# A change to a kernel

A Trainium2 kernel in raw Bass. Each change is traced through the code before it is run; then its result is given, and at the end why.

## The inputs

From the reference program:

~~~python
D_MODEL = 2048
BATCH = 1
SEQ = 512
DEPTH = 1
CHUNK = 64
N_MIXERS = 2
EPS = 1e-6
SSM_EXPAND = 2
D_INNER = SSM_EXPAND * D_MODEL
SSM_HEADDIM = 64
SSM_HEADS = D_INNER // SSM_HEADDIM
SSM_GROUPS = 8
SSM_HEADS_PER_GROUP = SSM_HEADS // SSM_GROUPS
SSM_STATE = 128
SSM_CONV = 4
SSD_CHUNK = CHUNK
CONV_DIM = D_INNER + 2 * SSM_GROUPS * SSM_STATE
SSM_IN = D_INNER + CONV_DIM + SSM_HEADS
DT_MIN = 1e-3
DT_MAX = 1e-1
POOL_EXPAND = 2
D_POOL = POOL_EXPAND * D_MODEL
POOL_WINDOWS = (2, 4, 8, 16)
POOL_GROUPS = len(POOL_WINDOWS)
POOL_GROUP_DIM = D_POOL // POOL_GROUPS
D_MIX = D_MODEL
D_RNN = D_MIX // 2
RNN_BLOCKS = 16
RNN_BLOCK = D_RNN // RNN_BLOCKS
CONV_WIDTH = 4
LRU_C = 8.0
MLA_HEADS = 8
QK_NOPE = 128
QK_ROPE = 64
V_HEAD = 128
D_ATT = MLA_HEADS * V_HEAD
Q_LORA = 512
KV_LORA = 512
ROPE_THETA = 10000.0
Q_BLOCK = 128
IN_SPLITS = (D_RNN, D_RNN, Q_LORA, KV_LORA, QK_ROPE, D_ATT)
D_IN = D_RNN + D_RNN + Q_LORA + KV_LORA + QK_ROPE + D_ATT
ADA_SCALE = 0.5
def setup_inputs(seed=0):
    out = dict(first_inputs(seed))
    for name, value in second_inputs(seed + 1).items():
        if name != "x":
            out[name + "_2"] = value
    return out
def setup_inputs(seed=0):
    import zlib
    import numpy as np
    out = dict(_drawn_inputs(seed))
    spreads = {}
    factors = {'ssm_conv_b': 5.634,
     'b_ada_2': 5.668,
     'conv_b_2': 8.0,
     'b_rg_a_2': 200.0,
     'b_rg_x_2': 64.0,
     'q_a_norm_2': 8.0,
     'w_uq_2': 3.723,
     'kv_a_norm_2': 8.0,
     'q_norm_nope_2': 8.0,
     'q_norm_rope_2': 8.0,
     'k_norm_nope_2': 8.0,
     'k_norm_rope_2': 8.0,
     'w_rg_a_2': 2.772}
    for name, (base, spread) in spreads.items():
        noise = np.random.default_rng([zlib.crc32(name.encode()), seed]).standard_normal(out[name].shape)
        drawn = base * np.exp(spread * noise) if base else spread * noise
        out[name] = __import__('jax').numpy.asarray(drawn.astype(out[name].dtype))
    for name, factor in factors.items():
        out[name] = (out[name] * factor).astype(out[name].dtype)
    return out
~~~

## The kernel

This version passes the check below. Parts that the changes do not touch are left out, as marked.

~~~python
from contextlib import ExitStack
import numpy as np
import concourse.bass as bass
from concourse import mybir
F32 = mybir.dt.float32
F32R = mybir.dt.float32r
I32 = mybir.dt.int32
ALU = mybir.AluOpType
ACT = mybir.ActivationFunctionType
AX_X = mybir.AxisListType.X
P = 128
SEQ = 512
NT = SEQ // P
D = 2048
KB = D // P
EPS = 1e-6
D_INNER = 4096
GROUPS = 8
HPG = 8
# ... lines 20 to 26 left out
Q = P
NQ = SEQ // Q
RING = 4
UKT = 4
UCOL = 256
UNIT = UKT * UCOL
UPP = KB // UKT
PANELS = 5
GU = PANELS * UPP
KR_UNITS = KB // UKT
# ... lines 37 to 39 left out
ROW_LN, ROW_QA, ROW_KVA = 96, 112, 116
ROW_NORM = 224
# ... lines 42 to 45 left out
RNN_BLOCKS = 8
ATT_HEADS = 8
NOPE, ROPE, VH = 128, 64, 128
QH = NOPE + ROPE
PAIRS = ATT_HEADS // 2
LORA_KB = 4
COL_QKV, COL_KR, COL_GA = 2048, 3072, 3136
LRU_C = 8.0
SM_SCALE = float(QH) ** -0.5
SERIES_TO = 0.25
NEG = -1.0e30
TKT, TCOL = 2, 512
OUT1_UPP = D_INNER // P // TKT
Y_HALF = D_INNER // P // 2
Y_LAST = (D_INNER // P - GB) // 2
OUT2_UPP = KB // TKT
OUT_PANELS = D // TCOL
U_OUT1 = GROUPS * GU
L_OUT1 = GROUPS * (GU // RING + 2)
AHEAD = 2
# ... lines 66 to 74 stand in the diff
    return L_OUT1 + (unit - U_OUT1) // RING + (unit > U_OUT1)
LRU_STEPS = 18
PAIR_STEPS = 21
# ... lines 78 to 88 left out
class Steps:
    def __init__(self, eng, sem):
        self.eng, self.sem, self.n, self.base = eng, sem, 0, 0
    def done(self, instruction):
        instruction.then_inc(self.sem, 1)
        self.n += 1
    def wait(self, behind=0):
        self.eng.wait_ge(self.sem, self.base + (self.n - behind))
    def enter(self, g, per):
        self.base = (g - 1) * per
        self.first = self.n
    def leave(self, times, per):
        assert self.n - self.first == per, (self.n - self.first, per)
        self.n = self.first + times * per
        self.base = 0
def columns(ap, start, size):
    return ap[:, bass.ds(start, size)]
def build_program(nc, x, ln_g, final_g, ssm_w_in, ssm_conv_w, ssm_conv_b, ssm_dt_bias, ssm_a_log, ssm_d,
# ... lines 107 to 110 left out
    with ctx:
        sem_names = {}
        def sem(name):
            assert name not in sem_names
            sem_names[name] = ctx.enter_context(nc.semaphore(name))
            return sem_names[name]
        def sb(name, shape, dt=F32, scope=ctx):
            return scope.enter_context(nc.sbuf_tensor(name, shape, dt))
        cs_rows = nc.dram_tensor("cs_rows", (HEADS, SEQ), F32).ap()
# ... lines 120 to 122 left out
        ps = ctx.enter_context(nc.psum_tensor("ps", [P, 8, 512], F32))
        w_raw = sb("w_raw", [P, RING, UNIT])
        w_hi = sb("w_hi", [P, RING, UNIT], F32R)
        w_lo = sb("w_lo", [P, RING, UNIT], F32R)
        ident = sb("ident", [P, P])
        ones = sb("ones", [P, P])
        cols = sb("cols", [P, 4 * P])
        ysq = sb("ysq", [P, SEQ])
        small = sb("small", [P, 64])
        yrs, x1ss, x1rs = small[:, 0:4], small[:, 4:8], small[:, 8:12]
        rsq, rskv, krs = small[:, 12:16], small[:, 16:20], small[:, 20:24]
# ... lines 134 to 184 left out
        yt = sb("yt", [P, GB, SEQ], F32, scope_g)
        scope_g.close()
        scope1.close()
# ... lines 188 to 193 stand in the diff
        y_in = sb("y_in", [P, 2, 2, SEQ], F32, scope_o)
        y_parts += [[sb(f"y_{what}{i}", [P, Y_HALF, SEQ], F32R, scope_o) for what in ("hi", "lo")]
                    for i in range(1, 2)]
        x1p = sb("x1p", [P, NT, TCOL], F32, scope_o)
        scope_o.close()
        def y_block(b, low):
            return y_parts[b // Y_HALF][low][:, b % Y_HALF, :]
# ... lines 201 to 207 stand in the diff
        h_lo = sb("h_lo", [P, KB, SEQ], F32R, scope_f)
        lt = [sb(f"lt{i}", [P, SEQ], F32, scope_f) for i in range(6)]
        wblk = sb("wblk", [P, 2, P], F32, scope_f)
        lc = sb("lc", [P, 8], F32, scope_f)
# ... lines 212 to 218 stand in the diff
        prob = sb("prob", [P, 2, SEQ], F32, scope_a)
        pt = sb("pt", [P, NT, SEQ], F32, scope_a)
        qt = sb("qt", [P, 2, SEQ], F32, scope_a)
        kt = sb("kt", [P, 2, SEQ], F32, scope_a)
        qpt = sb("qpt", [P, SEQ], F32, scope_a)
        kpt = sb("kpt", [P, SEQ], F32, scope_a)
# ... lines 225 to 236 stand in the diff
        scope_z = ExitStack()
        y2_hi = sb("y2_hi", [P, KB, SEQ], F32R, scope_z)
# ... lines 239 to 241 left out
        scope_z.close()
        scope2.close()
        scope_e = ExitStack()
        x1t = sb("x1t", [P, NT, D], F32, scope_e)
        xh = sb("xh", [P, NT, D], F32, scope_e)
        scope_e.close()
        scope_e2 = ExitStack()
        sb("under_gate", [P, RNN_BLOCKS * SEQ], F32, scope_e2)
# ... lines 250 to 274 left out
        raw_landed = [sem(f"raw_landed{s}") for s in range(RING)]
        hi_ready = sem("hi_ready")
        lo_ready = sem("lo_ready")
        unit_used = sem("unit_used")
# ... lines 279 to 350 left out
        f_bank_freed = sem("f_bank_freed")
# ... lines 352 to 360 left out
        rnn_done = sem("rnn_done")
        gains_landed = sem("gains_landed")
        mask_ready = sem("mask_ready")
# ... lines 364 to 371 stand in the diff
        c_hi_ready = sem("c_hi_ready")
        c_lo_ready = sem("c_lo_ready")
# ... lines 374 to 409 left out
        def unit_ap(ring, slot, cols_=UCOL):
            return ring[:, slot, 0:UKT * cols_].rearrange("p (k n) -> p k n", k=UKT)
# ... lines 412 to 422 left out
        def _(sp):
# ... lines 424 to 448 left out
            def body(g, prev, cur):
                if not cur:
                    return
                for u in range(GU):
# ... lines 453 to 456 left out
                    src = w_in_rows[:, kq * UKT:(kq + 1) * UKT, :]
# ... lines 458 to 467 left out
                    if prev or u >= RING:
                        sp.wait_ge(lo_ready, wait)
                    for to, rows_, at, n in loads:
                        sp.dma_start(to, rows_[:, :, bass.ds(at, n)]).then_inc(raw_landed[s], 16)
# ... lines 472 to 483 left out
            def load(unit, slot, view, src):
                sp.wait_ge(lo_ready, unit)
                sp.dma_start(view, src).then_inc(raw_landed[slot], 16)
# ... lines 487 to 489 left out
            def out1_units(i, us):
                at = i * TCOL
                for u in us:
                    if i == 0 and u < RING:
                        sp.wait_ge(lo_ready, U_OUT1 + u - RING + 1)
                        for k in range(TKT):
                            sp.dma_start(tok_view(w_raw, u)[:, k, :], w_rows[:, u * TKT + k, 0:TCOL]
                                         ).then_inc(raw_landed[u], 16)
# ... lines 498 to 543 left out
            def load_panel(i, unit, col):
                at = col if isinstance(col, int) else sp.snap(col)
                for u in range(UPP):
                    n = unit + u - RING + 1
                    load(n if isinstance(n, int) else sp.snap(n), u % RING, unit_ap(w_raw, u % RING),
                         w2_rows[:, u * UKT:(u + 1) * UKT, bass.ds(at, UCOL)])
            load_panel(0, U_RNN, 0)
            sp.wait_ge(unit_used, U_RNN - OUT1_UPP // 2)
# ... lines 552 to 560 left out
            sp.wait_ge(xh_ready, NT * OUT_PANELS - 2)
            sp.dma_start(gate_in[:], ada_part[:, 2 * D:]).then_inc(ada_in_landed, 16)
            with sp.Fori(1, RNN_PANELS) as i:
# ... lines 564 to 574 stand in the diff
                for u in range(4):
                    cols_, rows_ = (2 * QH, uq_rows) if u < 2 else (TCOL, ukv_rows)
                    n = sp.snap(i * 4 + (U_PAIR + u - RING + 1))
                    at = sp.snap(i * cols_)
                    load(n, u, tok_view(w_raw, u, cols_),
                         rows_[:, u % 2 * TKT:(u % 2 + 1) * TKT, bass.ds(at, cols_)])
            w_rows = w_out_2[0].rearrange("(k p) n -> p k n", p=P)
            def out2_units(i, us):
                fixed = isinstance(i, int)
                at = i * TCOL if fixed else sp.snap(i * TCOL)
                for u in us:
                    n = i * OUT2_UPP + (U_OUT2 + u - RING + 1)
                    load(n if fixed else sp.snap(n), u % RING, tok_view(w_raw, u % RING),
                         w_rows[:, u * TKT:(u + 1) * TKT, bass.ds(at, TCOL)])
            def out2_rest(i):
# ... lines 590 to 593 left out
                sp.dma_start(xo[:], x1_tok[:, :, bass.ds(at, TCOL)]).then_inc(xo_landed, 16)
                out2_units(i, range(RING, OUT2_UPP))
            out2_units(0, range(RING))
            sp.wait_ge(unit_used, U_OUT2)
# ... lines 598 to 604 left out
        def _(pool):
# ... lines 606 to 627 left out
            def load_cs(g, c):
                src = cs_rows[bass.ds(g * HPG, HPG), c * Q:(c + 1) * Q]
                pool.dma_start(csb[:, c % 2, :, :], src.partition_broadcast(P)).then_inc(csb_landed[c % 2], 16)
# ... lines 631 to 635 left out
            def body(g, prev, cur):
# ... lines 637 to 645 left out
                if prev:
                    pool.wait_ge(yt_ready, gp * NQ + NQ)
                    pool.dma_start(y_rows[bass.ds(gp * GB * P, GB * P), :].rearrange("(b p) n -> p b n", p=P),
# ... lines 649 to 657 left out
            walk(pool, body)
            pool.wait_ge(h_lo_ready, KB)
            pool.wait_ge(x1_free, 16 * (OUT_PANELS + 1))
            st.done(nc.gpsimd.memset(wblk[:], 0.0))
            st.wait()
            pool.sem_inc(gates_free, 1)
            with pool.Fori(0, RNN_BLOCKS) as j:
                pool.wait_ge(gates_free, j + 1)
                for kind, w in enumerate((w_rg_a_2, w_rg_x_2)):
                    for h in range(2):
# ... lines 668 to 673 stand in the diff
                pool.dma_start(gain_c[:, k:k + 1], gain[0].rearrange("(c o) -> c o", o=1)).then_inc(gains_landed, 16)
            for k, gain in enumerate((q_norm_rope_2, k_norm_rope_2)):
                pool.dma_start(gain_b[:, k * ROPE:(k + 1) * ROPE], gain[0].partition_broadcast(P)
# ... lines 677 to 683 left out
            with pool.Fori(0, PAIRS) as g:
                st.enter(g + 1, 6)
# ... lines 686 to 696 left out
                lo_, hi_ = (q_tok[:, :, :, NOPE + k * ROPE // 2:NOPE + (k + 1) * ROPE // 2] for k in range(2))
# ... lines 698 to 706 left out
        def _(act):
            act.wait_ge(rows_zeroed, 1)
            for at, gain in ((ROW_LN, ln_g[0]), (ROW_CONV_W[0], ssm_conv_w[0, 0]), (ROW_CONV_W[1], ssm_conv_w[0, 1]),
                             (ROW_QA, q_a_norm_2[0]), (ROW_KVA, kv_a_norm_2[0])):
                src = gain.rearrange("(b c) -> b c", c=P)
                act.dma_start(vrows[at:at + src.shape[0], 0, :], src).then_inc(gain_rows_landed, 16)
# ... lines 713 to 726 left out
            def hi(g, u):
# ... lines 728 to 731 left out
                act.wait_ge(raw_landed[s], (g * 7 + 7 * ahead + 2 + n // RING + n // (3 * UPP)) * 16)
                if not fixed or g or u >= RING:
                    act.wait_ge(unit_used, g * GU + u - RING + 1)
                nc.scalar.activation(w_hi[:, s, :], w_raw[:, s, :], ACT.Copy).then_inc(hi_ready, 1)
            act.wait_ge(cols_ready, 1)
            for kb in range(KB):
# ... lines 738 to 744 left out
                nc.scalar.activation(hn_hi[:, kb, :], ps[:, 2 + kb % X_BANKS, :], ACT.Copy,
                                     scale=cols[:, ROW_LN + kb:ROW_LN + kb + 1]).then_inc(hn_hi_ready, 1)
            act.wait_ge(consts_made, 2)
            def dt_hi():
                act.wait_ge(dt_landed, 16 * 4)
                nc.scalar.activation(dt_w[:, :, 0, :], dt_raw[:], ACT.Copy).then_inc(dt_w_ready, 1)
# ... lines 751 to 758 left out
            def take_raw(g, j):
                act.wait_ge(unit_used, g * GU + (j + 1) * UPP)
# ... lines 761 to 765 left out
            def conv_tap(g, j):
                first = isinstance(g, int) and g == 0
# ... lines 768 to 774 left out
                for b in range(2):
                    dst = bct[:, b, :] if j == 0 else xst[:, 2 * j - 2 + b, :]
                    ins = nc.scalar.activation(dst, xraw[:, 2 * j + b, 3:3 + SEQ], ACT.Identity,
                                               bias=gconv[:, 4, 2 * j + b:2 * j + b + 1],
                                               scale=gconv[:, 3, 2 * j + b:2 * j + b + 1])
                ins.then_inc(tap_ready, 1)
            def conv_tanh(g, j):
# ... lines 782 to 786 left out
                src = bct[:, :, :] if j == 0 else xst[:, 2 * j - 2:2 * j, :]
# ... lines 788 to 839 left out
            def split_hi(unit, slot, landed):
                act.wait_ge(raw_landed[slot], landed * 16)
                act.wait_ge(unit_used, unit - RING + 1)
                nc.scalar.activation(w_hi[:, slot, :], w_raw[:, slot, :], ACT.Copy).then_inc(hi_ready, 1)
# ... lines 844 to 846 left out
            def y_hi(j):
                for b in (2 * j, 2 * j + 1):
                    if b % 2 == 0:
                        act.wait_ge(y_in_landed[j % 2], 16 * (j // 2 + 1))
                    if b == 0:
                        act.wait_ge(unit_used, U_OUT1)
                    nc.scalar.activation(y_block(b, 0), y_in[:, j % 2, b % 2, :], ACT.Copy,
                                         scale=cols[:, ROW_NORM + b:ROW_NORM + b + 1]).then_inc(y_hi_ready, 1)
            walk(act, body)
            act.wait_ge(yt_ready, GROUPS * NQ)
            for j in range(Y_HALF // 2, Y_HALF):
                if j == Y_HALF // 2 + 1:
                    nc.scalar.activation(gz[:], yt[:], ACT.Square).then_inc(y_squared, 1)
# ... lines 860 to 913 left out
            for kb in range(KB + 1):
                if kb < KB:
# ... lines 916 to 918 left out
                    nc.scalar.activation(h_mod[:, kb % 4, :], ps[:, 4 + kb % 4, :], ACT.Identity,
                                         bias=shc[:, kb:kb + 1], scale=scc[:, kb:kb + 1]).then_inc(h_mod_ready, 1)
# ... lines 921 to 929 left out
            for u in range(UPP):
                if u == UPP - 1:
                    for n in range(2):
                        if n:
                            act.wait_ge(unit_used, U_RNN + UPP)
                        else:
                            act.wait_ge(f_bank_done, 1)
                        nc.scalar.activation(xr[:, n, :], ps[:, n, :], ACT.Copy).then_inc(f_bank_freed, 1)
                split_hi(U_RNN + RING + u, u, landed_before(U_RNN) + 2)
            def late_tables():
                act.wait_ge(tables_asked, 1)
                nc.scalar.activation(le[1][:], le[1][:], ACT.Exp, scale=-1.0).then_inc(tables_ready, 1)
                act.wait_ge(tables_asked, 2)
# ... lines 943 to 951 stand in the diff
                                                 ).then_inc(f_bank_freed, 1)
                            act.wait_ge(unit_used, i * UPP + (unit + UPP))
                            nc.scalar.activation(dst[:, bass.ds(i * 2 + 1, 1), :], ps[:, 1:2, :], ACT.Copy
                                                 ).then_inc(f_bank_freed, 1)
# ... lines 956 to 962 stand in the diff
                        if u == 1:
                            act.wait_ge(gates_summed, i + (lru + 1))
                            nc.scalar.activation(lt[1][:], ps[:, 4, :], ACT.Tanh, bias=lc[:, 5:6], scale=0.5)
                            nc.scalar.activation(lt[2][:], ps[:, 5, :], ACT.Tanh, bias=lc[:, 6:7], scale=0.5
                                                 ).then_inc(gates_free, 1)
                            nc.scalar.activation(lt[3][:], gr[:, bass.ds(j, 1), :].rearrange("p o n -> p (o n)"),
                                                 ACT.Tanh, scale=0.5).then_inc(gates_ready, 1)
                        if u == 2:
                            act.wait_ge(logs_ready, i + (lru + 1))
                            nc.scalar.activation(lt[0][:], lt[1][:], ACT.Exp)
# ... lines 973 to 992 stand in the diff
            act.wait_ge(latent_rms_ready, 1)
            def pair(g, prev, cur):
                gp = g - 1
                for k in range(8):
                    if cur and k in (1, 3):
                        to, n, r = (q_tok, 2 * QH, rsq) if k == 1 else (kv_tok, TCOL, rskv)
                        act.wait_ge(unit_used, g * 4 + (U_PAIR + k + 1))
                        for t in range(NT):
                            ins = nc.scalar.activation(to[:, t, :, :].rearrange("p h n -> p (h n)"), ps[:, t, 0:n],
                                                       ACT.Copy, scale=r[:, t:t + 1])
                        ins.then_inc(q_read if k == 1 else kv_read, 1)
                    if cur and k < 4:
                        split_hi(g * 4 + (U_PAIR + RING + k), k, g + (landed_before(U_PAIR) + 2))
# ... lines 1006 to 1017 left out
                    if cur and k == 2:
                        act.wait_ge(q_read, g + 1)
                        nc.scalar.activation(sqt[:], q_tok[:], ACT.Square).then_inc(sq_ready, 1)
# ... lines 1021 to 1028 left out
                if cur:
                    act.wait_ge(pair_turned, g + 1)
                    nc.scalar.activation(qt[:], ps[:, 0:2, :], ACT.Copy, scale=gain_c[:, 0:1])
                    nc.scalar.activation(kt[:], ps[:, 2:4, :], ACT.Copy, scale=gain_c[:, 1:2]).then_inc(qk_ready, 1)
                    act.wait_ge(pe_turned, g + 2)
                    nc.scalar.activation(qpt[:], ps[:, 4, :], ACT.Copy).then_inc(qk_ready, 1)
# ... lines 1035 to 1039 left out
            act.wait_ge(unit_used, U_OUT2)
            for b in range(KB):
                src = xr[:, b, :] if b < 8 else ga[:, b - 8, :]
                nc.scalar.activation(y2_hi[:, b, :], src, ACT.Copy).then_inc(y2_hi_ready, 1)
            def out2_panel(i, last):
# ... lines 1045 to 1054 left out
                act.dma_start(out_tok[:, :, bass.ds(i * TCOL, TCOL)], oo[:]).then_inc(out_stored, 16)
# ... lines 1056 to 1060 left out
        def _(dve):
# ... lines 1062 to 1075 left out
            nc.vector.tensor_copy(cols[:, 0:P], ps[:, 7, 0:P]).then_inc(cols_ready, 1)
# ... lines 1077 to 1094 left out
            def lo(g, u):
                s = u % RING
                dve.wait_ge(hi_ready, g * GU + u + 1)
                nc.vector.tensor_tensor(w_lo[:, s, :], w_raw[:, s, :], w_hi[:, s, :].bitcast(F32),
                                        ALU.subtract).then_inc(lo_ready, 1)
            for kb in range(KB):
                if kb % UKT == 0:
                    lo(0, kb // UKT)
                if kb == 2 * UKT:
                    dve.wait_ge(cols_turned, 2)
                    nc.vector.tensor_copy(cols[:, P:], ps[:, 6, P:]).then_inc(cols_ready, 1)
# ... lines 1106 to 1131 left out
            def softplus():
# ... lines 1133 to 1151 left out
                for t in range(NT):
                    last = nc.vector.scalar_tensor_tensor(adt[:, t, :], alog_b[:], -1.0, prep[:, t, :],
# ... lines 1154 to 1171 left out
            def ada_rows(g, k):
# ... lines 1173 to 1180 left out
                ins = nc.vector.scalar_tensor_tensor(ada_acc[:], ada_raw[:, k % 2, :], silu_c[:, k:k + 1],
# ... lines 1182 to 1215 left out
            def chunk_prepare(gp, c):
# ... lines 1217 to 1222 left out
                for r in range(HPG):
                    ins = nc.vector.tensor_scalar(seg[:, r, :], csb[:, s, r, :], cs[:, r:r + 1], 0.0,
# ... lines 1225 to 1259 left out
            def chunk_skip(gp, c):
# ... lines 1261 to 1263 left out
                for b in range(GB):
                    ins = nc.vector.scalar_tensor_tensor(
# ... lines 1266 to 1328 left out
            def split_lo(unit, slot):
                dve.wait_ge(hi_ready, unit + 1)
                nc.vector.tensor_tensor(w_lo[:, slot, :], w_raw[:, slot, :], w_hi[:, slot, :].bitcast(F32),
                                        ALU.subtract).then_inc(lo_ready, 1)
# ... lines 1333 to 1341 left out
            def mean_eps(out_, in_, n, eps=EPS):
                return nc.vector.tensor_scalar(out_, in_, 1.0 / n, eps, ALU.mult, ALU.add)
# ... lines 1344 to 1383 left out
            def x1_sum(i):
                dve.wait_ge(x1g_squared, i * NT + NT)
                for k, s_ in enumerate((x1ss, x1gs)):
                    part = x1_part[:, k, :]
                    if i == 0:
                        ins = nc.vector.tensor_copy(s_, part)
                    else:
                        ins = nc.vector.tensor_tensor(s_, s_, part, ALU.add)
# ... lines 1392 to 1417 left out
            dve.sem_inc(f_bank_freed, 2)
# ... lines 1419 to 1432 left out
            def scale_x1(c, t):
# ... lines 1434 to 1436 left out
                src = x1t[:, t, at] if c < OUT_PANELS - 1 else xh[:, t, at]
                nc.vector.tensor_scalar(xh[:, t, at], src, x1rr[:, t:t + 1], None, ALU.mult).then_inc(xh_ready, 1)
            for t in range(2):
                scale_x1(0, t)
            for kb in range(KB):
# ... lines 1442 to 1447 left out
                nc.vector.tensor_tensor(h_lo[:, kb, :], h_mod[:, kb % 4, :], h_hi[:, kb, :].bitcast(F32),
                                        ALU.subtract).then_inc(h_lo_ready, 1)
# ... lines 1450 to 1499 left out
            for part in TURN:
                st.wait()
                st.done(nc.vector.scalar_tensor_tensor(ra[0][:], ra[1][:], -part, ra[0][:], ALU.mult, ALU.add))
# ... lines 1503 to 1507 left out
            st.done(nc.vector.tensor_tensor(ra[1][:], ra[1][:], ra[2][:], ALU.add))
            st.done(nc.vector.tensor_scalar(ra[0][:], ra[0][:], -PI32, PI32, ALU.max, ALU.min))
# ... lines 1510 to 1519 stand in the diff
                        gb = gr[:, bass.ds(j, 1), :].rearrange("p o n -> p (o n)")
                    for u in range(UPP):
                        if lru is not None and u == 3:
# ... lines 1523 to 1533 stand in the diff
                st.done(nc.vector.tensor_scalar(lt[0][:], xb, lc[:, 3:4], lc[:, 4:5], ALU.mult, ALU.add))
                for k in (2, 1, 0):
                    off = TAPS - 1 - k
                    st.wait()
                    ins = nc.vector.scalar_tensor_tensor(lt[0][:, off:], xb[:, 0:SEQ - off], lc[:, k:k + 1],
                                                         lt[0][:, off:], ALU.mult, ALU.add)
                    if k:
                        st.done(ins)
                ins.then_inc(xc_ready, 1)
            def lru_logs(gb, n):
# ... lines 1544 to 1562 left out
                nc.vector.tensor_tensor(lt[4][:], lt[4][:], lt[5][:], ALU.subtract).then_inc(var_ready, 1)
            def lru_tail(xb, gb, n):
                dve.wait_ge(dev_ready, n)
                st.done(nc.vector.scalar_tensor_tensor(lt[4][:], lt[4][:], 0.5, lt[2][:], ALU.mult, ALU.mult))
                st.wait()
                st.done(nc.vector.tensor_tensor_scan(lt[1][:], lt[0][:], lt[4][:], 0.0, ALU.mult, ALU.add))
                st.wait()
# ... lines 1570 to 1601 stand in the diff
            nc.vector.reciprocal(small[:, 12:24], small[:, 12:24]).then_inc(latent_rms_ready, 1)
            dve.wait_ge(latent_rms_ready, 1)
            def rotate(dst, src, shape):
# ... lines 1605 to 1610 left out
                lo_, hi_ = src[..., 0:ROPE // 2], src[..., ROPE // 2:ROPE]
                for a, (h_, c_) in zip(temps, ((lo_, cos), (hi_, sin), (lo_, sin), (hi_, cos))):
                    st.done(nc.vector.tensor_tensor(a, h_, c_, ALU.mult))
                st.wait()
                for d in dst:
                    st.done(nc.vector.tensor_tensor(d[..., 0:ROPE // 2], temps[0], temps[1], ALU.subtract))
                    last = nc.vector.tensor_tensor(d[..., ROPE // 2:ROPE], temps[2], temps[3], ALU.add)
# ... lines 1618 to 1627 left out
            rotate([qpe[:, :, 0, :], qpe[:, :, 1, :]], kr_tok[:], [P, NT, ROPE // 2]).then_inc(kpe_ready, 1)
            def pair(g, prev, cur):
                gp = g - 1
                for k in range(11):
# ... lines 1632 to 1668 left out
                    if cur and k == 5:
# ... lines 1670 to 1675 left out
                        mean_eps(nrm[:, 2, :, :], nrm[:, 2, :, :], NOPE).then_inc(root_asked, 1)
                    if cur and k == 6:
# ... lines 1678 to 1680 left out
                        for k_, a in ((0, q_tok), (2, kv_tok)):
                            v_ = a[:, :, :, 0:NOPE].rearrange("p t h n -> p (t h) n")
                            ins = nc.vector.tensor_tensor(
                                v_, v_, nrm[:, k_, :, :].rearrange("p t h -> p (t h)").unsqueeze(2).broadcast_to(
                                    [P, 2 * NT, NOPE]), ALU.mult)
                        ins.then_inc(nope_normed, 1)
                if prev:
                    head_out(gp, 1)
                if cur:
                    dve.wait_ge(kv_read, g + 1)
                    nc.vector.tensor_copy(vt[:], kv_tok[:, :, :, NOPE:]).then_inc(v_ready, 1)
# ... lines 1692 to 1698 left out
            nc.vector.tensor_copy(kpt[:], ps[:, 5, :]).then_inc(kpt_ready, 1)
# ... lines 1700 to 1705 left out
            for b in range(KB):
                src = xr[:, b, :] if b < 8 else ga[:, b - 8, :]
# ... lines 1708 to 1712 left out
            def out2_panel(i, last):
                for u in range(OUT2_UPP):
                    if u == OUT2_UPP - 1:
                        dve.wait_ge(xo_landed, i * 16 + 16)
                        dve.wait_ge(out_stored, i * 16 + 16)
                        for t in range(NT):
# ... lines 1719 to 1725 left out
                            ins = nc.vector.scalar_tensor_tensor(oo[:, t, :], xo[:, t, :], x1rs[:, t:t + 1],
# ... lines 1727 to 1738 left out
        def _(pe):
# ... lines 1740 to 1768 left out
            def three(out_, a_hi, a_lo, b_hi, b_lo, start, stop):
                nc.tensor.matmul(out_, a_hi, b_hi, start=start, stop=False)
                nc.tensor.matmul(out_, a_hi, b_lo, start=False, stop=False)
                return nc.tensor.matmul(out_, a_lo, b_hi, start=False, stop=stop)
# ... lines 1773 to 1885 left out
            def tok_unit(unit_wait, slot, n, lhs, kb0, first, last, freed=None, done=None):
                pe.wait_ge(lo_ready, unit_wait)
                for t in range(NT):
                    if first and freed is not None:
                        freed(t)
                    at = slice(t * P, (t + 1) * P)
                    for k in range(TKT):
                        w = [r[:, slot, k * n:(k + 1) * n] for r in (w_hi, w_lo)]
                        mm = three(ps[:, t, 0:n], *(a(kb0 + k)[:, at] for a in lhs), *w,
                                   first and k == 0, last and k == TKT - 1)
                    if last and done is not None and t < NT - 1:
                        mm.then_inc(done, 1)
                mm.then_inc(unit_used, 1)
            def blocks(tensors):
                return [lambda b, a=a: a[:, b, :] for a in tensors]
            def out1_unit(i, u):
                pe.wait_ge(y_lo_ready, (u + 1) * TKT)
# ... lines 1903 to 1939 left out
            def first_panel(u):
                pe.wait_ge(lo_ready, U_RNN + u + 1)
                pe.wait_ge(h_lo_ready, (u + 1) * UKT)
                for n in range(2):
                    if u == 0:
                        pe.wait_ge(f_bank_freed, n + 1)
# ... lines 1946 to 1951 left out
                mm.then_inc(unit_used, 1)
# ... lines 1953 to 1964 left out
            def panels(part, unit, count, lru=None, first=0):
                with pe.Fori(first, count) as i:
                    for u in range(UPP):
                        pe.wait_ge(lo_ready, i * UPP + (unit + u + 1))
                        for n in range(2):
                            if u == 0:
                                pe.wait_ge(f_bank_freed, i * 2 + (part * 8 + n + 1))
                            for k in range(UKT):
                                kb = u * UKT + k
                                w = [unit_ap(r, u)[:, k, n * P:(n + 1) * P] for r in (w_hi, w_lo)]
                                mm = three(ps[:, n, :], *w, h_hi[:, kb, :], h_lo[:, kb, :],
                                           kb == 0, kb == KB - 1)
                            if n == 0 and u == UPP - 1:
                                mm.then_inc(f_bank_done, 1)
                        mm.then_inc(unit_used, 1)
                        if lru is not None and u == 1:
                            j = i + (lru + 1)
                            pe.wait_ge(xc_ready, j)
                            pe.wait_ge(wblk_landed, i * 64 + (lru + 1) * 64)
                            for kind in range(2):
                                mm = nc.tensor.matmul(ps[:, 4 + kind, :], wblk[:, kind, :], lt[0][:],
                                                      start=True, stop=True)
                            mm.then_inc(gates_summed, 1)
# ... lines 1988 to 2014 stand in the diff
                    mm = nc.tensor.transpose(ps[:, 5, t * P:(t + 1) * P],
                                             qpe[:, t, :, :].rearrange("p h n -> p (h n)"), ident[:])
                mm.then_inc(kpe_turned, 1)
                pe.sem_inc(pe_turned, 1)
            def score(gp, k):
# ... lines 2020 to 2026 left out
                rows = slice(h * ROPE, (h + 1) * ROPE)
                nc.tensor.matmul(out_, qpt[rows, at], kpt[rows, 0:n], start=False, stop=False)
# ... lines 2029 to 2039 left out
            def head_sum(gp, h):
# ... lines 2041 to 2043 left out
                for kb in range(NT):
                    mm = nc.tensor.matmul(ps[:, 7, kb * P:], vt[:, kb, h, :], pt[:, kb, kb * P:],
                                          start=kb == 0, stop=kb == NT - 1)
                mm.then_inc(head_summed, 1)
            def pair(g, prev, cur):
# ... lines 2049 to 2051 left out
                for k in range(10):
                    if cur and k < 4:
                        half = k % 2
                        if k == 2:
                            pe.wait_ge(q_read, g + 1)
# ... lines 2057 to 2068 stand in the diff
                        pe.wait_ge(qk_ready, 2 * g)
                        pe.wait_ge(v_ready, g)
                    if prev and k < 8:
# ... lines 2072 to 2076 left out
                if cur:
                    pe.wait_ge(nope_normed, g * 2 + 2)
                    for h in range(2):
                        for t in range(NT):
                            at = slice(t * P, (t + 1) * P)
                            nc.tensor.transpose(ps[:, h, at], q_tok[:, t, h, 0:NOPE], ident[:])
# ... lines 2083 to 2100 left out
            with pe.Fori(0, OUT_PANELS) as i:
                for u in range(OUT2_UPP):
                    pe.wait_ge(y2_lo_ready, (u + 1) * TKT)
# ... lines 2104 to 2123 left out
~~~

## The check

Each version is built for the chip and then run in the instruction-level simulator with its race detector on. The run must end, and the outputs must be finite and agree with the reference within bounds. A version can fail by a data race, a semaphore race, a deadlock, NaN or inf, wrong values, a read of memory that it has not written, or a refusal by the build. The simulator fills memory that was never written with NaN and refuses most reads of bytes that still belong to an earlier tile.

## Change 1, to the kernel above

~~~diff
--- before.py
+++ after.py
@@ -66,9 +66,9 @@
 U_RNN = U_OUT1 + OUT_PANELS * OUT1_UPP
 RNN_PANELS, QKV_PANELS, GA_PANELS = 8, 4, 4
 U_QKV = U_RNN + RNN_PANELS * UPP
-U_GA = U_QKV + QKV_PANELS * UPP
-U_KR = U_GA + GA_PANELS * UPP
-U_PAIR = U_KR + KR_UNITS
+U_KR = U_QKV + QKV_PANELS * UPP
+U_GA = U_KR + KR_UNITS
+U_PAIR = U_GA + GA_PANELS * UPP
 U_OUT2 = U_PAIR + PAIRS * 4
 U_END = U_OUT2 + OUT_PANELS * OUT2_UPP
 def landed_before(unit):
@@ -188,6 +188,7 @@
         gateb = sb("gateb", [P, D])
         rope_t = sb("rope_t", [P, 2, NT, ROPE // 2])
         lconst = sb("lconst", [P, 8, RNN_BLOCKS])
+        kr_tok = sb("kr_tok", [P, NT, ROPE])
         scope_o = ExitStack()
         y_parts = [[sb(f"y_{what}{i}", [P, Y_HALF, SEQ], F32R, scope_o) for what in ("hi", "lo")]
                    for i in range(1)]
@@ -201,7 +202,10 @@
         scope2 = ExitStack()
         xr = sb("xr", [P, RNN_BLOCKS, SEQ], F32, scope2)
         ga = sb("ga", [P, RNN_BLOCKS, SEQ], F32, scope2)
-        qkvc = sb("qkvc", [P, 2 * LORA_KB, SEQ], F32, scope2)
+        scope_q = ExitStack()
+        qkvc = sb("qkvc", [P, 2 * LORA_KB, SEQ], F32, scope_q)
+        scope_q.close()
+        c_lo = sb("c_lo", [P, 2 * LORA_KB, SEQ], F32R, scope2)
         scope_f = ExitStack()
         gr = sb("gr", [P, RNN_BLOCKS, SEQ], F32, scope_f)
         h_hi = sb("h_hi", [P, KB, SEQ], F32R, scope_f)
@@ -212,7 +216,6 @@
         scope_f.close()
         scope_a = ExitStack()
         c_hi = sb("c_hi", [P, 2 * LORA_KB, SEQ], F32R, scope_a)
-        c_lo = sb("c_lo", [P, 2 * LORA_KB, SEQ], F32R, scope_a)
         q_tok = sb("q_tok", [P, NT, 2, QH], F32, scope_a)
         kv_tok = sb("kv_tok", [P, NT, 2, NOPE + VH], F32, scope_a)
         sqt = sb("sqt", [P, NT, 2, QH], F32, scope_a)
@@ -225,12 +228,10 @@
         vt = sb("vt", [P, NT, 2, VH], F32, scope_a)
         qpe = sb("qpe", [P, NT, 2, ROPE], F32, scope_a)
         rt = [sb(f"rt{i}", [P, NT, 2, ROPE // 2], F32, scope_a) for i in range(4)]
-        kr_tok = sb("kr_tok", [P, NT, ROPE], F32, scope_a)
         gain_b = sb("gain_b", [P, 2 * ROPE], F32, scope_a)
         gain_c = sb("gain_c", [P, 2], F32, scope_a)
         maskn = sb("maskn", [P, P], F32, scope_a)
         gth = sb("gth", [P, 2, SEQ], F32, scope_a)
-        latent_sq = (pt[:], kv_tok[:].rearrange("p t h n -> p t (h n)"))
         nrm = sb("nrm", [P, 3, NT, 2], F32, scope_a)
         sm = sb("sm", [P, 4, 8], F32, scope_a)
         scope_a.close()
@@ -364,8 +365,6 @@
         kr_taken = sem("kr_taken")
         kr_turned = sem("kr_turned")
         kr_ready = sem("kr_ready")
-        kr_squared = sem("kr_squared")
-        latent_squared = sem("latent_squared")
         latent_added = sem("latent_added")
         latent_summed = sem("latent_summed")
         latent_rms_ready = sem("latent_rms_ready")
@@ -564,11 +563,11 @@
                 load_panel(i, i * UPP + U_RNN, i * UCOL)
             with sp.Fori(0, QKV_PANELS) as i:
                 load_panel(i, i * UPP + U_QKV, i * UCOL + COL_QKV)
-            with sp.Fori(0, GA_PANELS) as i:
-                load_panel(i, i * UPP + U_GA, i * UCOL + COL_GA)
             for u in range(KR_UNITS):
                 load(U_KR + u - RING + 1, u, unit_ap(w_raw, u, ROPE),
                      w2_rows[:, u * UKT:(u + 1) * UKT, COL_KR:COL_KR + ROPE])
+            with sp.Fori(0, GA_PANELS) as i:
+                load_panel(i, i * UPP + U_GA, i * UCOL + COL_GA)
             uq_rows = w_uq_2[0].rearrange("(k p) n -> p k n", p=P)
             ukv_rows = w_ukv_2[0].rearrange("(k p) n -> p k n", p=P)
             with sp.Fori(0, PAIRS) as i:
@@ -668,6 +667,24 @@
                         pool.dma_start(wblk[h * 64:(h + 1) * 64, kind, h * 64:(h + 1) * 64],
                                        w[0, bass.ds(j * 2 + h, 1), :, :].rearrange("o i j -> (o i) j")
                                        ).then_inc(wblk_landed, 16)
+            pool.wait_ge(f_bank_freed, 2 * (RNN_PANELS + QKV_PANELS + 1))
+            pool.wait_ge(rnn_done, NT)
+            for part in range(2):
+                acc, tmp = gr[:, 2 + part, :], gr[:, 1, :]
+                for b in range(LORA_KB):
+                    src = qkvc[:, part * LORA_KB + b, :]
+                    if b:
+                        st.wait()
+                        st.done(nc.gpsimd.tensor_tensor(tmp, src, src, ALU.mult))
+                        st.wait()
+                        ins = nc.gpsimd.tensor_tensor(acc, acc, tmp, ALU.add)
+                    else:
+                        ins = nc.gpsimd.tensor_tensor(acc, src, src, ALU.mult)
+                    if b < LORA_KB - 1:
+                        st.done(ins)
+                    else:
+                        ins.then_inc(latent_added, 1)
+                pool.wait_ge(latent_added, part + 1)
             pool.wait_ge(unit_used, U_PAIR)
             pool.wait_ge(rnn_done, RNN_BLOCKS)
             for k, gain in enumerate((q_norm_nope_2, k_norm_nope_2)):
@@ -943,9 +960,22 @@
                 for k in range(2):
                     nc.scalar.activation(rope_t[:, k, :, :], ra[1 - k][:], ACT.Sin).then_inc(tables_ready, 1)
             late_tables()
+            def kr_hi(u):
+                act.wait_ge(raw_landed[u], (landed_before(U_KR) + 1) * 16)
+                act.wait_ge(unit_used, U_KR + u - RING + 1)
+                nc.scalar.activation(unit_ap(w_hi, u, 2 * ROPE)[:, :, 0:ROPE], unit_ap(w_raw, u, ROPE), ACT.Copy
+                                     ).then_inc(hi_ready, 1)
+            def make_c_hi(b):
+                at = b + ROW_QA
+                nc.scalar.activation(c_hi[:, bass.ds(b, 1), :].rearrange("p o n -> p (o n)"),
+                                     qkvc[:, bass.ds(b, 1), :].rearrange("p o n -> p (o n)"), ACT.Copy,
+                                     scale=cols[:, bass.ds(at, 1)]).then_inc(c_hi_ready, 1)
             def panels(part, unit, count, dst, lru=None, first=0):
                 with act.Fori(first, count) as i:
                     for u in range(UPP):
+                        if part == 3 and u == 1:
+                            act.wait_ge(latent_added, 1)
+                            make_c_hi(i)
                         if u == UPP - 1:
                             act.wait_ge(f_bank_done, i + (part * 4 + 1))
                             nc.scalar.activation(dst[:, bass.ds(i * 2, 1), :], ps[:, 0:1, :], ACT.Copy
@@ -956,7 +986,10 @@
                             if lru is not None:
                                 act.wait_ge(var_ready, i + (lru + 1))
                                 nc.scalar.activation(lt[4][:], lt[4][:], ACT.Sqrt).then_inc(dev_ready, 1)
-                        split_hi(i * UPP + (unit + RING + u), u, i + (landed_before(unit) + 2))
+                        if part == 2 and first:
+                            kr_hi(u)
+                        else:
+                            split_hi(i * UPP + (unit + RING + u), u, i + (landed_before(unit) + 2))
                         if lru is None:
                             continue
                         j = i + lru
@@ -973,20 +1006,14 @@
                             nc.scalar.activation(lt[4][:], lt[4][:], ACT.Exp).then_inc(decays_ready, 1)
             panels(0, U_RNN, 4, xr, first=1)
             panels(1, U_RNN + 16, 4, gr)
-            panels(2, U_QKV, 4, qkvc, 0)
+            panels(2, U_QKV, 3, qkvc, 0)
+            panels(2, U_QKV, 4, qkvc, 0, first=3)
+            for u in range(RING):
+                split_hi(U_GA + u, u, landed_before(U_GA) + 1)
             panels(3, U_GA, 4, ga, 4)
-            for u in range(RING):
-                split_hi(U_PAIR + u, u, landed_before(U_PAIR) + 1)
             act.wait_ge(rnn_done, RNN_BLOCKS)
-            act.wait_ge(unit_used, U_PAIR)
-            for b in range(2 * LORA_KB):
-                at = ROW_QA + b
-                nc.scalar.activation(c_hi[:, b, :], qkvc[:, b, :], ACT.Copy, scale=cols[:, at:at + 1]
-                                     ).then_inc(c_hi_ready, 1)
-            for part, to in enumerate(latent_sq):
-                nc.scalar.activation(to, qkvc[:, part * 4:part * 4 + 4, :], ACT.Square).then_inc(latent_squared, 1)
-            act.wait_ge(kr_ready, 1)
-            nc.scalar.activation(sqt[:, :, 0, 0:ROPE], kr_tok[:], ACT.Square).then_inc(kr_squared, 1)
+            for b in range(LORA_KB, 2 * LORA_KB):
+                make_c_hi(b)
             act.wait_ge(root_asked, 3)
             nc.scalar.activation(small[:, 12:24], small[:, 12:24], ACT.Sqrt).then_inc(root_done, 1)
             act.wait_ge(gains_landed, 64)
@@ -1510,10 +1537,21 @@
             st.wait()
             nc.vector.tensor_scalar(ra[1][:], ra[1][:], -PI32, PI32, ALU.max, ALU.min).then_inc(tables_asked, 1)
             dve.wait_ge(tables_ready, 3)
+            def kr_lo(u):
+                dve.wait_ge(hi_ready, U_KR + u + 1)
+                w = unit_ap(w_hi, u, 2 * ROPE)
+                nc.vector.tensor_tensor(w[:, :, ROPE:], unit_ap(w_raw, u, ROPE), w[:, :, 0:ROPE].bitcast(F32),
+                                        ALU.subtract).then_inc(lo_ready, 1)
+            def make_c_lo(b):
+                at = b + ROW_QA
+                dve.wait_ge(c_hi_ready, b + 1)
+                c, src, hi_ = (a[:, bass.ds(b, 1), :].rearrange("p o n -> p (o n)") for a in (c_lo, qkvc, c_hi))
+                nc.vector.scalar_tensor_tensor(c, src, cols[:, bass.ds(at, 1)], hi_.bitcast(F32),
+                                               ALU.mult, ALU.subtract).then_inc(c_lo_ready, 1)
             def panels(unit, count, lru=None, first=0):
                 with dve.Fori(first, count) as i:
                     if lru is not None:
-                        st.enter(i + 1, LRU_STEPS)
+                        st.enter(i + (1 - first), LRU_STEPS)
                         j = i + lru
                         n = i + (lru + 1)
                         xb = xr[:, bass.ds(j, 1), :].rearrange("p o n -> p (o n)")
@@ -1523,11 +1561,16 @@
                             lru_tail(xb, gb, n)
                         if lru is not None and u == 0:
                             lru_conv(xb, j)
-                        split_lo(i * UPP + (unit + RING + u), u)
+                        if unit == U_QKV and first:
+                            kr_lo(u)
+                        else:
+                            split_lo(i * UPP + (unit + RING + u), u)
                         if lru is not None and u == 1:
                             lru_logs(gb, n)
+                        if unit == U_GA and u == 2:
+                            make_c_lo(i)
                 if lru is not None:
-                    st.leave(count, LRU_STEPS)
+                    st.leave(count - first, LRU_STEPS)
             def lru_conv(xb, j):
                 st.done(nc.vector.tensor_copy(lc[:], lconst[:, :, bass.ds(j, 1)].rearrange("p k o -> p (k o)")))
                 st.wait()
@@ -1570,32 +1613,29 @@
                 nc.vector.scalar_tensor_tensor(xb, lt[1][:], 0.5, gb, ALU.mult, ALU.mult).then_inc(rnn_done, 1)
             panels(U_RNN, 4, first=1)
             panels(U_RNN + 16, 4)
-            panels(U_QKV, 4, 0)
+            panels(U_QKV, 3, 0)
+            panels(U_QKV, 4, 0, first=3)
+            for u in range(RING):
+                split_lo(U_GA + u, u)
+            dve.wait_ge(unit_used, U_GA)
+            nc.vector.tensor_copy(ysq[:], ps[:, 2, :]).then_inc(kr_taken, 1)
             panels(U_GA, 4, 4)
-            for u in range(RING):
-                split_lo(U_PAIR + u, u)
-            dve.wait_ge(unit_used, U_PAIR)
-            nc.vector.tensor_copy(kpt[0:ROPE, :], ps[0:ROPE, 0, :]).then_inc(kr_taken, 1)
-            for b in range(2 * LORA_KB):
-                dve.wait_ge(c_hi_ready, b + 1)
-                at = ROW_QA + b
-                nc.vector.scalar_tensor_tensor(c_lo[:, b, :], qkvc[:, b, :], cols[:, at:at + 1],
-                                               c_hi[:, b, :].bitcast(F32), ALU.mult, ALU.subtract
-                                               ).then_inc(c_lo_ready, 1)
-            for part, sq in enumerate(latent_sq):
-                dve.wait_ge(latent_squared, part + 1)
-                st.done(nc.vector.tensor_tensor(sq[:, 0:2, :], sq[:, 0:2, :], sq[:, 2:4, :], ALU.add))
-                st.wait()
-                nc.vector.tensor_tensor(sq[:, 0, :], sq[:, 0, :], sq[:, 1, :], ALU.add).then_inc(latent_added, 1)
+            for b in range(LORA_KB, 2 * LORA_KB):
+                make_c_lo(b)
             dve.wait_ge(kr_turned, 1)
-            nc.vector.tensor_copy(kr_tok[:], ps[:, 6, 0:NT * ROPE].rearrange("p (t n) -> p t n", t=NT)
-                                  ).then_inc(kr_ready, 1)
-            dve.wait_ge(kr_squared, 1)
-            st.done(nc.vector.tensor_reduce(krs, sqt[:, :, 0, 0:ROPE], AX_X, ALU.add))
+            kr_parts = ps[:, 3, :].rearrange("p (t k n) -> p t k n", t=NT, k=2)
+            st.done(nc.vector.tensor_copy(kr_tok[:], kr_parts[:, :, 0, :]))
+            st.wait()
+            nc.vector.tensor_tensor(kr_tok[:], kr_tok[:], kr_parts[:, :, 1, :], ALU.add).then_inc(kr_ready, 1)
+            dve.wait_ge(kr_ready, 1)
+            kr_sq = ysq[:, 0:NT * ROPE].rearrange("p (t n) -> p t n", t=NT)
+            st.done(nc.vector.tensor_tensor(kr_sq, kr_tok[:], kr_tok[:], ALU.mult))
+            st.wait()
+            st.done(nc.vector.tensor_reduce(krs, kr_sq, AX_X, ALU.add))
             st.wait()
             st.done(mean_eps(krs, krs, ROPE))
             dve.wait_ge(latent_summed, 2)
-            st.done(mean_eps(small[:, 12:20], ps[:, 4, 0:8], 4 * P))
+            st.done(mean_eps(small[:, 12:20], ps[:, 6, 0:8], 4 * P))
             st.wait()
             dve.sem_inc(root_asked, 1)
             dve.wait_ge(root_done, NT + 4)
@@ -1988,27 +2028,33 @@
             panels(0, U_RNN, 4, first=1)
             panels(1, U_RNN + 16, 4)
             panels(2, U_QKV, 4, 0)
-            panels(3, U_GA, 4, 4)
-            pe.wait_ge(f_bank_freed, 34)
             for u in range(KR_UNITS):
                 pe.wait_ge(lo_ready, U_KR + u + 1)
                 for k in range(UKT):
                     kb = u * UKT + k
-                    w = [unit_ap(r, u, ROPE)[:, k, :] for r in (w_hi, w_lo)]
-                    mm = three(ps[0:ROPE, 0, :], *w, h_hi[:, kb, :], h_lo[:, kb, :], kb == 0, kb == KB - 1)
+                    w = unit_ap(w_hi, u, 2 * ROPE)[:, k, :]
+                    if kb == 0:
+                        nc.tensor.matmul(ps[:, 2, :], w, h_hi[:, kb, :], start=True, stop=False)
+                    mm = nc.tensor.matmul(ps[0:ROPE, 2, :], w[:, 0:ROPE], h_lo[:, kb, :], start=False, stop=False)
+                    if kb:
+                        mm = nc.tensor.matmul(ps[:, 2, :], w, h_hi[:, kb, :], start=False, stop=kb == KB - 1)
                 mm.then_inc(unit_used, 1)
-            pe.wait_ge(kr_taken, 1)
-            for t in range(NT):
-                mm = nc.tensor.transpose(ps[:, 6, t * ROPE:(t + 1) * ROPE], kpt[0:ROPE, t * P:(t + 1) * P],
-                                         ident[0:ROPE, 0:ROPE])
-            mm.then_inc(kr_turned, 1)
+            def turn_kr():
+                pe.wait_ge(kr_taken, 1)
+                for t in range(NT):
+                    mm = nc.tensor.transpose(ps[:, 3, t * P:(t + 1) * P], ysq[:, t * P:(t + 1) * P], ident[:])
+                mm.then_inc(kr_turned, 1)
             def sum_latents():
-                for part, sq in enumerate(latent_sq):
+                for part in range(2):
                     pe.wait_ge(latent_added, part + 1)
                     for t in range(NT):
-                        mm = nc.tensor.matmul(ps[:, 4, part * NT + t:part * NT + t + 1],
-                                              sq[:, 0, t * P:(t + 1) * P], ones[:, 0:1], start=True, stop=True)
+                        mm = nc.tensor.matmul(ps[:, 6, part * NT + t:part * NT + t + 1],
+                                              gr[:, 2 + part, t * P:(t + 1) * P], ones[:, 0:1], start=True, stop=True)
                     mm.then_inc(latent_summed, 1)
+            panels(3, U_GA, 1, 4)
+            turn_kr()
+            sum_latents()
+            panels(3, U_GA, 4, 4, first=1)
             def turn_kpe():
                 pe.wait_ge(kpe_ready, 1)
                 for t in range(NT):
@@ -2057,12 +2103,12 @@
                         if not prev:
                             pe.wait_ge(c_lo_ready, (k + 1) * TKT)
                         if k < 2:
-                            tok_unit(g * 4 + (U_PAIR + k + 1), k, 2 * QH, blocks((c_hi, c_lo)), half * TKT, half == 0, half == 1)
+                            tok_unit(g * 4 + (U_PAIR + k + 1), k, 2 * QH, blocks((c_hi, c_lo)), half * TKT,
+                                     half == 0, half == 1,
+                                     None if prev else lambda t: pe.wait_ge(f_bank_freed, 33 + min(t, 1)))
                         else:
                             tok_unit(g * 4 + (U_PAIR + k + 1), k, TCOL, blocks((c_hi, c_lo)), LORA_KB + half * TKT,
                                      half == 0, half == 1)
-                    if not prev and k == 1:
-                        sum_latents()
                     if not prev and k == 3:
                         turn_kpe()
                     if prev and k == 0:
~~~

### Trace

1. Hunks in order.
 - Constants: `U_KR` now precedes `U_GA`; `U_PAIR` follows GA.
 - Space: `kr_tok` moves to an outer scope. `qkvc` is closed and `c_lo` takes its 16 KiB. `c_hi` remains first in `scope_a`, over `gr` (both 8 x 512 x 4 bytes). `latent_sq` goes.
 - Semaphores: `kr_squared` and `latent_squared` go.
 - SP: KR loads before GA loads.
 - Pool: after the gate loop it waits `f_bank_freed`, `rnn_done`, squares `qkvc` into `gr[2]`, `gr[3]` with `gr[1]` as temporary, increments `latent_added`.
 - ACT: `kr_hi`, `make_c_hi` with a wait on `latent_added` in part 3 at u == 1; KR splits in the last QKV trip.
 - DVE: `kr_lo`, `make_c_lo`, `st.enter`/`st.leave` with `first`, the KR copy to `ysq`, `kr_parts` from bank 3.
 - PE: KR in bank 2, `turn_kr` in bank 3, `sum_latents` in bank 6 after GA trip 0, GA split 1 + 3, `f_bank_freed` waits in `tok_unit`.

2. Unit numbering. KR has 4 units, equal to RING, so every later unit keeps its slot. The last QKV trip splits `U_QKV + 16 + u`, which is `U_KR + u`; `kr_hi` waits `landed_before(U_KR) + 1`, the first load there. The GA prologue waits `landed_before(U_GA) + 1`; GA trip 3 splits `U_GA + 16 + u = U_PAIR + u` at `landed_before(U_GA) + 5`, equal to `landed_before(U_PAIR) + 1`. The counts agree with the SP order KR, GA, pair.

3. KR product. `kr_hi` fills columns 0:64 of each 128-column block and `kr_lo` columns 64:128, after `hi_ready`. PE waits `lo_ready, U_KR + u + 1`. The first matmul has `start=True` over all 128 partitions of bank 2; the 64-partition one follows with `start=False`. The Trainium skill's PSUM page says a matmul without `first_mm` adds where the bit is set, so rows 0:64 gather hi·h_hi + hi·h_lo and rows 64:128 gather lo·h_hi. The transposes and the later add of `kr_parts` join them. The values are right.

4. DVE step counts. `st.enter(i + (1 - first), ...)` gives base (i - first) * 18: for first=3, i=3 it is 0. `st.leave(count - first)` adds 3 * 18, then 1 * 18. These total the old 4 * 18.

5. Does the in-place `c_lo` over `qkvc` destroy what Pool still reads? `make_c_lo(i)` for i 0..3 waits `c_hi_ready`, which follows `latent_added` 1, the end of part 0. Blocks 4..7 are written after `rnn_done` 8 and GA. `make_c_hi(1)` overwrites the temporary `gr[1]`, but ACT's split at i=1, u=0 waits `unit_used` U_GA + 5, which PE reaches only after `sum_latents` waited `latent_added` 2. `make_c_hi(2)` and `(3)` come later still. Ordered, provided the semaphores are reached at all.

6. Who produces `latent_added`, and when? Pool, in code after
 `with pool.Fori(0, RNN_BLOCKS) as j: pool.wait_ge(gates_free, j + 1)`.
 The new block has the indentation of the `with`, so it runs after all 8 trips. `gates_free` gets 1 from `pool.sem_inc(gates_free, 1)`, then 1 per LRU block from ACT, at `if u == 1`, on the second Tanh.
 - Trip j=0: needs 1, met.
 - Trips j=1..4: need 2..5, met by LRU blocks 0..3 during the four QKV trips; the value is then 5.
 - Trip j=5: needs 6, the increment of LRU block 4.
 - Trip j=7: needs 8, the increment of LRU block 6, which is GA trip 2.

7. When does ACT process LRU block 4? In `panels(3, U_GA, 4, ga, 4)`, i=0, u=1. The body of that u starts with
 `if part == 3 and u == 1: act.wait_ge(latent_added, 1); make_c_hi(i)`
 and only afterwards comes `act.wait_ge(gates_summed, ...)` with the Tanh pair that increments `gates_free`. So ACT waits for `latent_added` 1 while `gates_free` is 5.
 Pool has finished trip j=4 and waits `gates_free` ≥ 6 in trip j=5; it cannot reach `pool.wait_ge(f_bank_freed, 26)`, let alone the squares. ACT waits on Pool and Pool waits on ACT.

8. Could something else raise either semaphore? `latent_added` is incremented only by the new Pool lines; the DVE increment of the old version was removed with `latent_sq`. `gates_free` guards `wblk`, a single buffer of which PE uses one load (64 counts) per block, so one increment per block is what the printed waits need. No printed line gives a second. The increment for block 4 stands behind the blocked ACT wait in program order on a single queue.

9. Do the rest stop too? DVE GA i=0 blocks at the latest at `make_c_lo(0)`, `c_hi_ready` 1. PE stops in GA trip 0, or at the latest in `sum_latents` on `latent_added`. Everything halts in GA trip 0.

10. Bank 3, later. PE `turn_kr` writes it after GA trip 0; DVE reads `kr_parts` only after `make_c_lo(7)`. The pair prologue's `tok_unit` at k=0, t=3 writes `ps[:, 3, 0:384]` after `c_lo_ready` 2, `lo_ready` U_PAIR + 1 and `f_bank_freed` 34, none of which follows the DVE read. The printed lines show no wait on `kr_ready` there; lines 2049 to 2051 are left out. This would be a race, but the run never gets so far.

11. Weighing. The cycle of steps 6 and 7 holds on every schedule: ACT needs `latent_added` 1 before it gives the `gates_free` that Pool's loop needs before it gives `latent_added`. The bank 3 overwrite is later and unreachable. The forecast is a hang in the first GA trip.

Verdict before the run: it deadlocks (chance of passing: 3 in 100).

### Result

The version deadlocked.

~~~text
DeadlockException: Deadlock detected!
simulate(): machine quiescent with 38 timeline(s) still parked — deadlock:
  Core 0: PL waits for ACT, ACT waits for PL.
  The program has branches, so an instruction said to be still to come may never run.
  Core 0: PL is stuck at I-9756 (FusedRegOps, just before kernel.py:667): gates_free (Sem204) is 5 and must be >= 6. ACT I-2302 (Activation, kern
~~~

## Trying a fix

Steps 6 and 7 found it: Pool's `gates_free` at 5, needing 6, is trip j=5 of the gate loop, while ACT holds LRU block 4's increment behind `latent_added` 1. The squares must precede trip j=5. Step 10's unguarded bank 3 gets a `kr_ready` wait too.

~~~diff
--- before.py
+++ after.py
@@ -661,5 +661,5 @@
             st.wait()
             pool.sem_inc(gates_free, 1)
-            with pool.Fori(0, RNN_BLOCKS) as j:
+            with pool.Fori(0, NT + 1) as j:
                 pool.wait_ge(gates_free, j + 1)
                 for kind, w in enumerate((w_rg_a_2, w_rg_x_2)):
@@ -686,4 +686,11 @@
                         ins.then_inc(latent_added, 1)
                 pool.wait_ge(latent_added, part + 1)
+            with pool.Fori(NT + 1, RNN_BLOCKS) as j:
+                pool.wait_ge(gates_free, j + 1)
+                for kind, w in enumerate((w_rg_a_2, w_rg_x_2)):
+                    for h in range(2):
+                        pool.dma_start(wblk[h * 64:(h + 1) * 64, kind, h * 64:(h + 1) * 64],
+                                       w[0, bass.ds(j * 2 + h, 1), :, :].rearrange("o i j -> (o i) j")
+                                       ).then_inc(wblk_landed, 16)
             pool.wait_ge(unit_used, U_PAIR)
             pool.wait_ge(rnn_done, RNN_BLOCKS)
@@ -2103,4 +2110,5 @@
                         if not prev:
                             pe.wait_ge(c_lo_ready, (k + 1) * TKT)
+                            pe.wait_ge(kr_ready, 1)
                         if k < 2:
                             tok_unit(g * 4 + (U_PAIR + k + 1), k, 2 * QH, blocks((c_hi, c_lo)), half * TKT,
~~~

Trips 0 to 4 need `gates_free` 5, and the squares need `f_bank_freed` 26 and `rnn_done` 4; all come from the QKV trips. Pool then serves blocks 5 to 7, so `wblk_landed` keeps its counts. `kr_ready` depends on GA work and `turn_kr`, never on the pair products, so its wait closes no cycle. The remaining risk is an overlap of the early `c_hi` or `c_lo`, or a fault in left-out lines, that the deadlock hid. Chance of passing: 77 in 100.

The patched version passed the check.

The run confirms the split loop and the `kr_ready` wait together; neither was tested alone, and no chip ran it. The cycle is cured. "The squares must precede trip j=5" holds for part 0 alone; part 1 is due only before trip j=6. "Step 10's unguarded bank 3" rests on left-out lines, 2049 to 2051 among them, so the need for the `kr_ready` wait is inferred. "all come from the QKV trips" is too wide: Pool gives the first `gates_free`, and 18 of `f_bank_freed` come earlier.

## Why change 1 failed

The rule comes from the code: each engine runs its own queue in order, and a wait is passed only when its semaphore has reached the value. In the original kernel no engine waited, before the end of its GA panels, for Pool work placed after the loop, so the full Pool loop was harmless.

A chip would hang as well: the Trainium skill's page "Debugging Trainium Hangs" lists unsatisfiable semaphore waits as a cause (not run).

The trace in hindsight. The forecast of a deadlock was right, and steps 6 and 7 decided it.

Step 9 is false in "Everything halts in GA trip 0". `lo_ready` for all four units of that trip comes from the DVE prologue and the fifth `wblk` load is issued, so PE can finish the trip and stops after it, in `sum_latents` on `latent_added` 1.

Step 10 names a possible second fault, bank 3 written by the first pair unit before DVE reads `kr_parts`, and marks its left-out lines. No run shows it: the deadlock came first, and the patched version guards it with the `kr_ready` wait.

To carry over. When work is appended after a loop on one engine and another engine is made to wait for it, count the loop's own waits and check that none of their increments stands behind the new wait, either in the other engine's program order or through the waits of a third engine.
